# A change to a kernel

A Trainium2 kernel in Tile. Each change is traced through the code before it is run; then its result is given, and at the end why.

## The inputs

From the reference program:

~~~python
D_MODEL = 1024
BATCH = 1
SEQ = 256
DEPTH = 2
CHUNK = 64
Q_BLOCK = 128
N_MIXERS = 2
EPS = 1e-6
MLA_HEADS = 16
MLA_NOPE = 64
MLA_ROPE = 32
MLA_V = 64
MLA_Q_LORA = 384
MLA_KV_LORA = 256
MLA_IN = MLA_Q_LORA + MLA_KV_LORA + MLA_ROPE
ROPE_THETA = 10000.0
SSM_EXPAND = 2
D_INNER = SSM_EXPAND * D_MODEL
SSM_HEADDIM = 64
SSM_HEADS = D_INNER // SSM_HEADDIM
SSM_GROUPS = 4
SSM_HPG = SSM_HEADS // SSM_GROUPS
SSM_STATE = 128
SSM_CONV = 4
SSM_CHUNK = CHUNK
CONV_DIM = D_INNER + 2 * SSM_GROUPS * SSM_STATE
SSM_IN = D_INNER + CONV_DIM + SSM_HEADS
D_FF = 2816
N_EXPERTS = 8
TOP_K = 2
D_EXPERT = 2816
kernel_name = "hybrid_mla_mamba2_moe_adaln_stream"
~~~

The reference program's inputs, by name, type and shape:

~~~text
x: float32 [1, 256, 1024]
c: float32 [1, 1024]
positions: int32 [1, 256]
ada_w: float32 [2, 1024, 6144]
ada_b: float32 [2, 6144]
norm_g: float32 [2, 2, 1024]
mla_w_in: float32 [1, 1024, 672]
mla_q_norm: float32 [1, 384]
mla_kv_norm: float32 [1, 256]
mla_w_uq: float32 [1, 384, 1536]
mla_w_ukv: float32 [1, 256, 2048]
mla_w_out: float32 [1, 1024, 1024]
ssm_w_in: float32 [1, 1024, 5152]
ssm_conv_w: float32 [1, 4, 3072]
ssm_conv_b: float32 [1, 3072]
ssm_dt_bias: float32 [1, 32]
ssm_a_log: float32 [1, 32]
ssm_d: float32 [1, 32]
ssm_norm: float32 [1, 2048]
ssm_w_out: float32 [1, 2048, 1024]
ffn_w_gate: float32 [1, 1024, 2816]
ffn_w_up: float32 [1, 1024, 2816]
ffn_w_down: float32 [1, 2816, 1024]
moe_w_router: float32 [1, 1024, 8]
moe_w_gate: float32 [1, 8, 1024, 2816]
moe_w_up: float32 [1, 8, 1024, 2816]
moe_w_down: float32 [1, 8, 2816, 1024]
final_norm: float32 [1024]
~~~

## The kernel

This version passes the check below. Parts that the changes do not touch are left out, as marked.

~~~python
import math
from contextlib import ExitStack
import numpy as np
import concourse.bass as bass
import concourse.tile as tile
from concourse import mybir
from concourse.bass import ds
from concourse._compat import with_exitstack
F32 = mybir.dt.float32
F32R = mybir.dt.float32r
I32 = mybir.dt.int32
U32 = mybir.dt.uint32
AF = mybir.ActivationFunctionType
ALU = mybir.AluOpType
AX = mybir.AxisListType
PSUM = bass.MemoryType.PSUM
P = 128
S = 256
D = 1024
DC = D // P
EPS = 1e-6
NH, NOPE, ROPE, VD = 16, 64, 32, 64
QL, KVL = 384, 256
DFF = 2816
DI = 2048
SH, SHD, SG, SN = 32, 64, 4, 128
HPG = SH // SG
NE = 8
ATT_SCALE = (NOPE + ROPE) ** -0.5
NEG = -1.0e30
MAGIC = 12582912.0
C_ID, C_V, C_U, C_IOTA, C_FREQ, C_SIGN = 0, 128, 256, 384, 512, 513
NCONST = 514
def const_array():
    a = np.zeros((P, NCONST), np.float32)
    k = np.arange(P)[:, None]
    j = np.arange(P)[None, :]
    a[:, C_ID:C_ID + P] = k == j
    a[:, C_V:C_V + P] = k > j
    a[:, C_U:C_U + P] = k <= j
    a[:, C_IOTA:C_IOTA + P] = j
    freq = (10000.0 ** (-np.arange(0, ROPE, 2) / ROPE)).astype(np.float32)
    a[:, C_FREQ] = freq[np.arange(P) % 16]
    a[:, C_SIGN] = np.where(np.arange(P) % 32 < 16, -1.0, 1.0)
    return a
def rows(ap, n, off=0):
    return bass.AP(tensor=ap.tensor, offset=ap.offset + off, ap=[[P, n], [1, P]])
def bcast(ap, n, off=0, parts=P):
    return bass.AP(tensor=ap.tensor, offset=ap.offset + off, ap=[[0, parts], [1, n]])
@with_exitstack
def body(ctx: ExitStack, tc, x, c, positions, ada_w, ada_b, norm_g,
         mla_w_in, mla_q_norm, mla_kv_norm, mla_w_uq, mla_w_ukv, mla_w_out,
         ssm_w_in, ssm_conv_w, ssm_conv_b, ssm_dt_bias, ssm_a_log, ssm_d, ssm_norm, ssm_w_out,
         ffn_w_gate, ffn_w_up, ffn_w_down,
         moe_w_router, moe_w_gate, moe_w_up, moe_w_down, final_norm, consts, out,
         dbg=None, stop=None):
    nc = tc.nc
    V, A, PE, G, SP = nc.vector, nc.scalar, nc.tensor, nc.gpsimd, nc.sync
    def mark(name, ap):
        if dbg is not None and name in dbg:
            SP.dma_start(dbg[name], ap)
    per = ctx.enter_context(tc.tile_pool(name="per", bufs=1, side="left"))
    rawp = ctx.enter_context(tc.tile_pool(name="rawp", bufs=8, side="left"))
    hlp = ctx.enter_context(tc.tile_pool(name="hlp", bufs=4, side="left"))
    xctx = ctx.enter_context(ExitStack())
    px = xctx.enter_context(tc.tile_pool(name="px", bufs=1, side="right"))
    dctx = ctx.enter_context(ExitStack())
    pd = dctx.enter_context(tc.tile_pool(name="pd", bufs=1, side="right"))
    nrm = dctx.enter_context(tc.tile_pool(name="nrm", bufs=2, side="right"))
    def scoped(ectx, name, bufs=1, side="right"):
        return ectx.enter_context(tc.tile_pool(name=name, bufs=bufs, side=side, reuse_waits="tile"))
    banks = {}
    def psum(ectx, **tags):
        pool = ectx.enter_context(tc.tile_pool(name="ps" + "_".join(tags), bufs=1, space=PSUM, reuse_waits="tile"))
        banks.clear()
        banks.update({t: (pool, t, n) for t, n in tags.items()})
    def pt(tag):
        pool, tag, n = banks[tag]
        return pool.tile([P, 512], F32, tag=tag, name=tag, bufs=n)
    def raw(n):
        t = rawp.tile([P, 2048], F32, tag="raw", name="raw")
        return t[:, :n]
    def load(ap, k):
        n = ap.shape[1]
        t = raw(k * n).rearrange("p (k n) -> p k n", k=k)
        SP.dma_start(t, ap.rearrange("(k p) n -> p k n", p=P))
        return t
    def load8(ap):
        return [load(ap[h * 512:(h + 1) * 512, :], 4) for h in range(2)]
    def hilo(n):
        hi = hlp.tile([P, 1024], F32R, tag="whi", name="whi")
        lo = hlp.tile([P, 1024], F32R, tag="wlo", name="wlo")
        return hi[:, :n], lo[:, :n]
    def split(hi, lo, src):
        A.copy(hi, src)
        V.tensor_sub(lo, src, hi)
    def parts(w):
        k, n = w.shape[1], w.shape[2]
        step = min(k, 1024 // n)
        res = []
        for k0 in range(0, k, step):
            hi, lo = hilo(step * n)
            hi = hi.rearrange("p (k n) -> p k n", k=step)
            lo = lo.rearrange("p (k n) -> p k n", k=step)
            split(hi, lo, w[:, k0:k0 + step, :])
            res += [(hi[:, i, :], lo[:, i, :]) for i in range(step)]
        return res
    def unit8(w, c0, n):
        return parts(w[0][:, :, c0:c0 + n]) + parts(w[1][:, :, c0:c0 + n])
    def cols(ws, sl):
        return [(hi[:, sl], lo[:, sl]) for hi, lo in ws]
    pctx = ctx.enter_context(ExitStack())
    psum(pctx, mm=5, n=2, m=1)
    cT = pd.tile([P, DC], F32, name="cT")
    SP.dma_start(cT, c.rearrange("o (k p) -> p (o k)", p=P))
    cond = pd.tile([P, DC], F32, name="cond")
    A.activation(cond, cT, AF.Silu)
    ones = per.tile([P, P], F32, name="ones")
    g2row = per.tile([P, D], F32, name="g2row")
    V.memset(ones, 1.0)
    eps_t = per.tile([P, 1], F32, name="eps_t")
    V.memset(eps_t, EPS)
    halfpi = per.tile([P, 1], F32, name="halfpi")
    V.memset(halfpi, math.pi / 2)
    cst = per.tile([P, NCONST], F32, name="cst")
    ident = cst[:, C_ID:C_ID + P]
    vecs = pd.tile([P, 3, P], F32, name="vecs")
    vecT = pd.tile([P, 3, P], F32, name="vecT")
    mod = pd.tile([P, 2, 48], F32, name="mod")
    def vec_block(b, n):
        ps = pt("n")
        PE.transpose(ps[:, :n], vecs[:n, b, :], ident[:n, :n])
        V.tensor_copy(vecT[:, b, :n], ps[:, :n])
    def ada_unit(i, u, keep=None, between=None):
        w = load8(ada_w[i, :, u * 512:(u + 1) * 512])
        if between is not None:
            between()
        acc = nrm.tile([P, 512], F32, tag="acc", name="acc") if keep is None else keep
        V.tensor_scalar(acc, w[0][:, 0, :], cond[:, 0:1], None, op0=ALU.mult)
        for k in range(1, DC):
            V.scalar_tensor_tensor(acc, w[k // 4][:, k % 4, :], cond[:, k:k + 1], acc, op0=ALU.mult, op1=ALU.add)
        if keep is not None:
            return
        ps = pt("m")
        for m in range(4):
            PE.matmul(ps[:, m:m + 1], acc[:, m * P:(m + 1) * P], ones[:, 0:1], start=True, stop=True)
        V.tensor_add(mod[:, i, 4 * u:4 * u + 4], ps[:, :4], vecT[:, 0, 48 * i + 4 * u:48 * i + 4 * u + 4])
    gsc = pd.tile([P, 2, 2, DC], F32, name="gsc")
    def make_gsc(i, t):
        sc = mod[:, i, 24 * t + 8:24 * t + 16]
        g = vecT[:, 0, 96 + 16 * i + 8 * t:96 + 16 * i + 8 * t + 8]
        V.scalar_tensor_tensor(gsc[:, i, t, :], sc, 1.0, g, op0=ALU.add, op1=ALU.mult)
    hT_hi = pd.tile([P, DC, S], F32R, name="hT_hi")
    hT_lo = pd.tile([P, DC, S], F32R, name="hT_lo")
    def rstd_of(src, nch, scale):
        ps = pt("n")
        for k in range(nch):
            sq = nrm.tile([P, S], F32, tag="sq", name="sq")
            A.activation(sq, src(k), AF.Square)
            PE.matmul(ps[:, :S], ones, sq, start=(k == 0), stop=(k == nch - 1))
        r = nrm.tile([P, S], F32, tag="rstd", name="rstd")
        A.activation(r, ps[:, :S], AF.Sqrt, bias=eps_t, scale=scale)
        V.reciprocal(r, r)
        return r
    def normmod(i, t):
        r = rstd_of(lambda k: xT[:, k, :], DC, 1.0 / D)
        for k in range(DC):
            g, sh = gsc[:, i, t, k:k + 1], mod[:, i, 24 * t + k:24 * t + k + 1]
            tt = nrm.tile([P, S], F32, tag="tt", name="tt")
            V.scalar_tensor_tensor(tt, xT[:, k, :], g, r, op0=ALU.mult, op1=ALU.mult)
            A.activation(hT_hi[:, k, :], tt, AF.Identity, bias=sh)
            V.scalar_tensor_tensor(hT_lo[:, k, :], tt, sh, hT_hi[:, k, :], op0=ALU.add, op1=ALU.subtract)
    def mm3(ps, pairs, first=True, last=True, skip=False):
        n = len(pairs)
        for i, ((whi, wlo), (ahi, alo)) in enumerate(pairs):
            PE.matmul(ps, whi, ahi, start=(first and i == 0), stop=False, skip_group_check=skip)
            PE.matmul(ps, whi, alo, start=False, stop=False, skip_group_check=skip)
            PE.matmul(ps, wlo, ahi, start=False, stop=(last and i == n - 1), skip_group_check=skip)
    def kouter(regions, act):
        n = len(act)
        for k in range(n):
            for ps, first, ws, sl in regions:
                mm3(ps, [((ws[k][0][:, sl], ws[k][1][:, sl]), act[k])], first=first and k == 0,
                    last=k == n - 1, skip=True)
    def halves(ps, ws):
        return [(ps[:, t * S:(t + 1) * S], t == 0, ws, slice(t * 128, (t + 1) * 128)) for t in range(2)]
    def resid(ps, k, i, t):
        V.scalar_tensor_tensor(xT[:, k, :], ps, mod[:, i, 24 * t + 16 + k:24 * t + 17 + k], xT[:, k, :],
                               op0=ALU.mult, op1=ALU.add)
    xT = px.tile([P, DC, S], F32, name="xT")
    with ExitStack() as ictx:
        x_in = scoped(ictx, "xin").tile([P, 2, D], F32, name="x_in")
        def x_load():
            SP.dma_start(x_in, x[0].rearrange("(j p) d -> p j d", p=P))
        def vec_load():
            SP.dma_start(cst, consts)
            SP.dma_start(vecs[0:96, 0, :], rows(ada_b, 96))
            SP.dma_start(vecs[96:128, 0, :], rows(norm_g, 32))
            SP.dma_start(vecs[0:3, 2, :], rows(mla_q_norm, 3))
            SP.dma_start(vecs[3:5, 2, :], rows(mla_kv_norm, 2))
            SP.dma_start(vecs[5:21, 2, :], rows(ssm_norm, 16))
            vec_block(0, 128)
            vec_block(2, 21)
        ada_unit(0, 0, between=vec_load)
        ada_unit(0, 1, between=x_load)
        for q in range(4):
            ps = pt("n")
            for i in range(4):
                cc, j = 2 * q + i // 2, i % 2
                PE.transpose(ps[:, i * P:(i + 1) * P], x_in[:, j, cc * P:(cc + 1) * P], ident)
            A.copy(xT[:, 2 * q:2 * q + 2, :], ps.rearrange("p (a s) -> p a s", a=2))
        ada_unit(0, 2)
        ada_unit(0, 3)
    make_gsc(0, 0)
    with ExitStack() as lctx:
        mp = scoped(lctx, "mla")
        mctx = lctx.enter_context(ExitStack())
        mi = scoped(mctx, "mlap")
        pos_i = nrm.tile([P, S], I32, tag="sq", name="pos_i")
        SP.dma_start(pos_i, bcast(positions, S))
        ct = mp.tile([P, S], F32, name="ct")
        st = mp.tile([P, S], F32, name="st")
        ang = nrm.tile([P, S], F32, tag="tt", name="ang")
        kk = nrm.tile([P, S], F32, tag="rstd", name="kk")
        V.tensor_copy(ang, pos_i)
        V.tensor_scalar(ang, ang, cst[:, C_FREQ:C_FREQ + 1], None, op0=ALU.mult)
        V.tensor_scalar(kk, ang, 1.0 / (2 * math.pi), None, op0=ALU.mult)
        V.tensor_scalar(kk, kk, MAGIC, None, op0=ALU.add)
        V.tensor_scalar(kk, kk, MAGIC, None, op0=ALU.subtract)
        pieces, rest = [], 2 * math.pi
        for bits in (5, 17, 26, None):
            v = rest if bits is None else math.floor(rest * 2 ** bits) / 2 ** bits
            pieces.append(v)
            rest -= v
        for v in pieces:
            V.scalar_tensor_tensor(ang, kk, -v, ang, op0=ALU.mult, op1=ALU.add)
        V.tensor_scalar(ang, ang, 3.1415925, -3.1415925, op0=ALU.min, op1=ALU.max)
        A.activation(st, ang, AF.Sin)
        V.tensor_scalar(st, st, cst[:, C_SIGN:C_SIGN + 1], None, op0=ALU.mult)
        V.scalar_tensor_tensor(kk, ang, -1.0, ang, op0=ALU.mult, op1=ALU.max)
        A.activation(ct, kk, AF.Sin, bias=halfpi, scale=-1.0)
        mark("ct", ct)
        mark("st", st)
        qT = mp.tile([98, NH, S], F32, name="qT")
        kT = mp.tile([98, NH, S], F32, name="kT")
        G.memset(qT[96:98], 0.0)
        G.memset(qT[96:98, :, 128:192], 1.0)
        G.memset(qT[96:97, :, 128:192], 0.0)
        G.memset(qT[96:97, :, 0:64], 1.0)
        G.memset(kT[96:98], 0.0)
        G.memset(kT[96:98, :, 192:256], NEG)
        G.memset(kT[96:97, :, 192:256], 0.0)
        G.memset(kT[96:97, :, 64:128], NEG)
        normmod(0, 0)
        mark("h", hT_hi.bitcast(F32))
        act = [(hT_hi[:, k, :], hT_lo[:, k, :]) for k in range(DC)]
        wkv = [load(mla_w_in[0, h * 512:(h + 1) * 512, QL:QL + KVL + ROPE], 4) for h in range(2)]
        wq = [load(mla_w_in[0, h * 512:(h + 1) * 512, 0:QL], 4) for h in range(2)]
        ws = []
        for k0, n in ((0, 3), (3, 1), (4, 3), (7, 1)):
            hi, lo = hilo(n * 320)
            hi = hi.rearrange("p (k n) -> p k n", k=n)
            lo = lo.rearrange("p (k n) -> p k n", k=n)
            for d0, s0, m in ((0, 0, 288), (288, 272, 16), (304, 256, 16)):
                split(hi[:, :, d0:d0 + m], lo[:, :, d0:d0 + m], wkv[k0 // 4][:, k0 % 4:k0 % 4 + n, s0:s0 + m])
            ws += [(hi[:, i, :], lo[:, i, :]) for i in range(n)]
        pr = mi.tile([P, 5, S], F32, name="pr")
        ps, ps2 = pt("mm"), pt("mm")
        kouter(halves(ps, ws) + [(ps2[:64, :S], True, ws, slice(256, 320))], act)
        A.copy(pr[:, 3:5, :], ps.rearrange("p (t s) -> p t s", t=2))
        t1 = mi.tile([32, S], F32, name="t1")
        t2 = mi.tile([32, S], F32, name="t2")
        V.tensor_mul(t1, ps2[0:32, :S], ct[0:32, :])
        V.tensor_mul(t2, ps2[32:64, :S], st[32:64, :])
        V.tensor_add(kT[64:96, 0, :], t1, t2)
        for h0, n in ((1, 1), (2, 2), (4, 4), (8, 8)):
            G.tensor_copy(kT[64:96, h0:h0 + n, :], kT[64:96, 0:n, :])
        def latent(k0, n, g0):
            r = rstd_of(lambda k: pr[:, k0 + k, :], n, 1.0 / (n * P))
            hi = mi.tile([P, n, S], F32R, name=f"lat_hi{k0}")
            lo = mi.tile([P, n, S], F32R, name=f"lat_lo{k0}")
            for k in range(n):
                g = vecT[:, 2, g0 + k:g0 + k + 1]
                nt = nrm.tile([P, S], F32, tag="tt", name="nt")
                V.scalar_tensor_tensor(nt, pr[:, k0 + k, :], g, r, op0=ALU.mult, op1=ALU.mult)
                split(hi[:, k, :], lo[:, k, :], nt)
            return [(hi[:, k, :], lo[:, k, :]) for k in range(n)]
        ckv = latent(3, 2, 3)
        ws = parts(wq[0]) + parts(wq[1])
        ps, ps2 = pt("mm"), pt("mm")
        for reg, k in ((ps[:, 0:S], 0), (ps[:, S:2 * S], 1), (ps2[:, 0:S], 2)):
            mm3(reg, list(zip(cols(ws, slice(k * P, (k + 1) * P)), act)))
            A.copy(pr[:, k, :], reg)
        v_sb = mp.tile([P, 2, NH * VD], F32, name="v_sb")
        wh = [load(mla_w_ukv[0, k * P:(k + 1) * P, :], 1)[:, 0, :].rearrange("p (h n) -> p h n", h=NH)
              for k in range(2)]
        for part in range(2):
            ws = []
            for k in range(2):
                hi, lo = hilo(1024)
                split(hi.rearrange("p (h n) -> p h n", h=NH), lo.rearrange("p (h n) -> p h n", h=NH),
                      wh[k][:, :, part * 64:part * 64 + 64])
                ws.append((hi, lo))
            if part == 0:
                for t in range(8):
                    ps = pt("mm")
                    sl = slice(t * 128, (t + 1) * 128)
                    mm3(ps[:, :S], list(zip(cols(ws, sl), ckv)))
# ... lines 309 to 317 left out
        cq = latent(0, 3, 0)
        for b in range(2):
            for i in range(2):
                wh = load(mla_w_uq[0, :, (2 * b + i) * 384:(2 * b + i + 1) * 384], 3)
                wh = wh.rearrange("p k (h n) -> p k h n", h=4)
                hi, lo = hilo(3 * 256)
                hi = hi.rearrange("p (k h n) -> p k h n", k=3, h=4)
                lo = lo.rearrange("p (k h n) -> p k h n", k=3, h=4)
                split(hi, lo, wh[:, :, :, 0:64])
                h0 = b * 8 + i * 4
                for t in range(2):
                    ps = pt("mm")
                    mm3(ps[:, :S], [((hi[:, k, 2 * t:2 * t + 2, :], lo[:, k, 2 * t:2 * t + 2, :]), cq[k])
                                    for k in range(3)])
                    A.copy(qT[0:64, h0 + 2 * t, :], ps[0:64, :S])
                    V.tensor_copy(qT[0:64, h0 + 2 * t + 1, :], ps[64:128, :S])
                hi, lo = hilo(3 * 256)
                hi = hi.rearrange("p (z k h n) -> p z k h n", z=2, k=3, h=4)
                lo = lo.rearrange("p (z k h n) -> p z k h n", z=2, k=3, h=4)
                for zz, d0, m, s0 in ((0, 0, 32, 64), (1, 0, 16, 80), (1, 16, 16, 64)):
                    split(hi[:, zz, :, :, d0:d0 + m], lo[:, zz, :, :, d0:d0 + m], wh[:, :, :, s0:s0 + m])
                sums = []
                for zz, tab in ((0, ct), (1, st)):
                    ps = pt("mm")
                    mm3(ps[:, :S], [((hi[:, zz, k], lo[:, zz, k]), cq[k]) for k in range(3)])
                    tt = mi.tile([P, S], F32, tag=f"qr{zz}", name="qr", bufs=2)
                    V.tensor_mul(tt, ps[:, :S], tab)
                    sums.append(tt)
                V.tensor_add(sums[0], sums[0], sums[1])
                for q in range(4):
                    A.copy(qT[64:96, h0 + q, :], sums[0][32 * q:32 * q + 32, :])
        mark("qT", qT)
        mark("kT", kT)
        mark("v", v_sb)
        mctx.close()
        pctx.close()
        psum(lctx, y=2, sc=2, tp=2, o=1, m=1)
        mw = scoped(lctx, "mlaw", 2)
        wo = load8(mla_w_out[0, :, 0:512]), load8(mla_w_out[0, :, 512:1024])
        oT_hi, oT_lo = hT_hi, hT_lo
        yps = [pt("y") for _ in range(2)]
        for hp in range(NH // 2):
            if hp % 2 == 0:
                ws = parts(wo[0][hp // 4][:, hp % 4:hp % 4 + 2, :])
            ops = pt("o")
            for h2 in range(2):
# ... lines 364 to 367 left out
                mx = mw.tile([P, 2], F32, tag="mx", name="mx")
# ... lines 369 to 371 left out
                pe = mw.tile([P, 384], F32, tag="pe", name="pe", bufs=3)
                sm = mw.tile([P, 2], F32, tag="sm", name="sm")
# ... lines 374 to 383 left out
                pT = mw.tile([P, 384], F32, tag="pT", name="pT", bufs=3)
# ... lines 385 to 388 left out
                PE.matmul(ops[r0:r0 + 64, 128:256], v_sb[:, 0, vs], pT[:, 128:256], start=True, stop=False)
                PE.matmul(ops[r0:r0 + 64, 128:256], v_sb[:, 1, vs], pT[:, 256:384], start=False, stop=True)
            split(oT_hi[:, hp, :], oT_lo[:, hp, :], ops[:, :S])
            kk = hp % 2
            for m in range(4):
                sl = slice(m * P, (m + 1) * P)
                mm3(yps[m // 2][:, (m % 2) * S:(m % 2 + 1) * S],
                    [((ws[kk][0][:, sl], ws[kk][1][:, sl]), (oT_hi[:, hp, :], oT_lo[:, hp, :]))],
                    first=(hp == 0 and m % 2 == 0), last=(hp == NH // 2 - 1), skip=True)
            if hp < 6:
                ada_unit(0, 4 + hp)
        make_gsc(0, 1)
        for m in range(4):
            resid(yps[m // 2][:, (m % 2) * S:(m % 2 + 1) * S], m, 0, 0)
        act = [(oT_hi[:, k, :], oT_lo[:, k, :]) for k in range(DC)]
        for u in range(2):
            ws = unit8(wo[1], u * 256, 256)
            ps = pt("sc")
            for t in range(2):
                mm3(ps[:, t * S:(t + 1) * S], list(zip(cols(ws, slice(t * P, (t + 1) * P)), act)))
            for t in range(2):
                resid(ps[:, t * S:(t + 1) * S], 4 + 2 * u + t, 0, 0)
    mark("x1", xT)
    if stop == "mla":
        return
    with ExitStack() as lctx:
        fw = scoped(lctx, "ffn", 2)
        psum(lctx, y=4, gu=3, m=1)
        banks["n"] = banks["m"]
        normmod(0, 1)
        act = [(hT_hi[:, k, :], hT_lo[:, k, :]) for k in range(DC)]
        yps = [pt("y") for _ in range(4)]
        nsl = (DFF + 511) // 512
        def ffn_gu(s):
            n = min(512, DFF - 512 * s)
            wg = load8(ffn_w_gate[0, :, s * 512:s * 512 + n])
            wu = load8(ffn_w_up[0, :, s * 512:s * 512 + n])
            ahi = fw.tile([P, 4, S], F32R, tag="ahi", name="ahi")
            alo = fw.tile([P, 4, S], F32R, tag="alo", name="alo")
            for u in range(n // 256):
                pg, pu = pt("gu"), pt("gu")
                wgs = unit8(wg, u * 256, 256)
                if s == 0 and u == 0:
                    wus = unit8(wu, u * 256, 256)
                    kouter(halves(pg, wgs) + halves(pu, wus), act)
                else:
                    kouter(halves(pg, wgs), act)
                    wus = unit8(wu, u * 256, 256)
                    kouter(halves(pu, wus), act)
                sg = fw.tile([P, 512], F32, tag="sg", name="sg")
                A.activation(sg, pg, AF.Silu)
                V.tensor_mul(sg, sg, pu)
                a2 = sg.rearrange("p (t s) -> p t s", t=2)
                split(ahi[:, 2 * u:2 * u + 2, :], alo[:, 2 * u:2 * u + 2, :], a2)
            return ahi, alo, n // P
        def ffn_down(s, ahi, alo, nch):
            last = s == nsl - 1
            for u in range(nch // 2):
                r0 = s * 512 + u * 256
                ws = parts(load(ffn_w_down[0, r0:r0 + 256, :], 2))
                for m in range(DC):
                    sl = slice(m * 128, (m + 1) * 128)
                    for k in range(2):
                        kk = 2 * u + k
                        mm3(yps[m // 2][:, (m % 2) * S:(m % 2 + 1) * S],
                            [((ws[k][0][:, sl], ws[k][1][:, sl]), (ahi[:, kk, :], alo[:, kk, :]))],
                            first=(s == 0 and kk == 0 and m % 2 == 0),
                            last=(last and kk == nch - 1), skip=True)
        def last_gate(u):
            acc = nrm.tile([P, 512], F32, tag="acc", name="acc")
            ada_unit(1, u, keep=acc)
            sl = slice((u - 10) * 512, (u - 9) * 512)
            ps = pt("m")
            PE.matmul(ps, ones, acc, start=True, stop=True)
            V.tensor_add(g2row[:, sl], ps, g2row[:, sl])
        SP.dma_start(g2row, bcast(ada_b, D, off=2 * 6 * D - D))
        todo = [(0, 10), (0, 11)] + [(1, u) for u in range(12)]
        prev = None
        for s in range(nsl):
            cur = ffn_gu(s)
            if prev is not None:
                ffn_down(s - 1, *prev)
            prev = cur
# ... lines 472 to 484 left out
    with ExitStack() as lctx:
        psum(lctx, y=4, s=2, **{"in": 2})
# ... lines 487 to 493 left out
        hcol = sp1.tile([32, 4], F32, name="hcol")
        SP.dma_start(hcol[:, 0:1], ssm_dt_bias.rearrange("o h -> h o"))
        SP.dma_start(hcol[:, 1:2], ssm_a_log.rearrange("o h -> h o"))
        d_bc = sp1.tile([P, SH], F32, name="d_bc")
        SP.dma_start(d_bc, bcast(ssm_d, SH))
        vec_block(1, 120)
        dcol = sp1.tile([P, 16], F32, name="dcol")
        dv = d_bc.rearrange("p (c t) -> p c t", t=2)
        V.tensor_copy(dcol[0:64, :], dv[0:64, :, 0])
        V.tensor_copy(dcol[64:128, :], dv[64:128, :, 1])
        A.activation(hcol[:, 2:3], hcol[:, 1:2], AF.Exp)
        V.tensor_scalar(hcol[:, 2:3], hcol[:, 2:3], -1.0, None, op0=ALU.mult)
        vr = sp1.tile([P, P], F32R, name="vr")
        V.tensor_copy(vr, cst[:, C_V:C_V + P])
        onesr = sp1.tile([P, P], F32R, name="onesr")
        V.tensor_copy(onesr, ones)
        umask = cst[:, C_U:C_U + P]
        normmod(1, 0)
        act = [(hT_hi[:, k, :], hT_lo[:, k, :]) for k in range(DC)]
        wr = load(ssm_w_in[0, :, 5120:5152], DC)
        wb = load8(ssm_w_in[0, :, 4096:4608])
        wdt = parts(wr)
        wb0 = unit8(wb, 0, 256)
        ps, psb0 = pt("in"), pt("in")
        kouter(halves(psb0, wb0) + [(ps[:32, :S], True, wdt, slice(0, 32))], act)
        dd = sp2.tile([64, S], F32, name="dd")
        xb = sp2.tile([32, S], F32, name="xb")
        e = sp2.tile([32, S], F32, name="e")
        z = sp2.tile([32, S], F32, name="z")
        w = sp2.tile([32, S], F32, name="w")
        q = sp2.tile([32, S], F32, name="q")
        V.tensor_scalar(xb, ps[:32, :S], hcol[:, 0:1], None, op0=ALU.add)
        V.scalar_tensor_tensor(e, xb, -1.0, xb, op0=ALU.mult, op1=ALU.max)
        A.activation(e, e, AF.Exp, scale=-1.0)
        V.tensor_scalar(z, e, 2.0, None, op0=ALU.add)
# ... lines 529 to 534 left out
        V.scalar_tensor_tensor(q, q, 1.0, z, op0=ALU.add, op1=ALU.mult)
        V.tensor_scalar(xb, xb, 0.0, None, op0=ALU.max)
# ... lines 537 to 539 left out
        dt_tok = sp1.tile([P, 2, 64], F32, name="dt_tok")
# ... lines 541 to 544 left out
        da_hi = sp1.tile([P, 2, SH], F32R, name="da_hi")
        da_lo = sp1.tile([P, 2, SH], F32R, name="da_lo")
        split(da_hi, da_lo, dt_tok[:, :, 32:64])
        tail = sp1.tile([P, SH], F32, name="tail")
# ... lines 549 to 552 left out
        def unit(w, u, evac, ps=None):
            if ps is None:
                ws = unit8(w, u * 256, 256)
                ps = pt("in")
                kouter(halves(ps, ws), act)
            for t in range(2):
                evac(2 * u + t, ps[:, t * S:(t + 1) * S])
        def conv(dst, ps, ch):
            cw = lambda j: vecT[:, 1, 24 * j + ch:24 * j + ch + 1]
            t = sc_.tile([P, S], F32, tag="cv", name="cv")
            A.activation(t, ps, AF.Identity, bias=vecT[:, 1, 96 + ch:97 + ch], scale=cw(3))
            for j in range(1, 4):
                V.scalar_tensor_tensor(t[:, j:], ps[:, :S - j], cw(3 - j), t[:, j:],
                                       op0=ALU.mult, op1=ALU.add)
            A.activation(dst, t, AF.Silu)
        bT = sp2.tile([P, SG, S], F32, name="bT")
        cmT = sp2.tile([P, SG, S], F32, name="cmT")
# ... lines 570 to 576 left out
        cb0 = sp1.tile([P, SG, S], F32, name="cb0")
        cb1 = sp1.tile([P, SG, P], F32, name="cb1")
# ... lines 579 to 587 left out
        def ssm_xdt(g, xg):
            xdt = sw.tile([P, 2, 512], F32, tag="xdt", name="xdt")
            for j in range(2):
                ps = pt("s")
                for t in range(4):
                    PE.transpose(ps[:, t * P:(t + 1) * P], xg[:, t, j * P:(j + 1) * P], ident)
                V.tensor_tensor(xdt[:, j, :].rearrange("p (h d) -> p h d", h=HPG),
                                ps.rearrange("p (h d) -> p h d", h=HPG),
                                dt_tok[:, j, HPG * g:HPG * g + HPG].unsqueeze(2).to_broadcast([P, HPG, SHD]),
                                ALU.mult)
            return xdt
        def ssm_decay(g):
            m0 = sw.tile([P, HPG, S], F32, tag="m0", name="m0", bufs=1)
            m1 = sw.tile([P, HPG, P], F32, tag="m1", name="m1", bufs=1)
            for q in range(2):
                h0 = HPG * g + 4 * q
                for j in range(2):
                    rs = []
                    for z, src in (("h", da_hi), ("l", da_lo)):
                        r = sw.tile([P, 4, P], F32R, tag="r" + z, name="r" + z)
# ... lines 608 to 627 left out
        def ssm_y(g, xg, zg, xdt, m0, m1):
# ... lines 629 to 643 left out
            yhi = sw.tile([P, 4, S], F32R, tag="yhi", name="yhi", bufs=1)
            ylo = sw.tile([P, 4, S], F32R, tag="ylo", name="ylo", bufs=1)
# ... lines 646 to 650 left out
        def ssm_out(g, u, yhi, ylo):
            r0 = g * 512 + u * 256
            ws = parts(load(ssm_w_out[0, r0:r0 + 256, :], 2))
            for m in range(DC):
                sl = slice(m * 128, (m + 1) * 128)
                for k in range(2):
                    kk = 2 * u + k
                    mm3(yps[m // 2][:, (m % 2) * S:(m % 2 + 1) * S],
                        [((ws[k][0][:, sl], ws[k][1][:, sl]), (yhi[:, kk, :], ylo[:, kk, :]))],
                        first=(g == 0 and kk == 0 and m % 2 == 0),
                        last=(g == SG - 1 and kk == 3), skip=True)
        prev = None
        for g in range(SG):
            xg = sw.tile([P, 4, S], F32, tag="xg", name="xg")
            zg = sw.tile([P, 4, S], F32, tag="zg", name="zg")
# ... lines 666 to 694 left out
    x_tok = ep.tile([P, 2, D], F32, name="x_tok")
    wrt = er.tile([P, DC, NE], F32, name="wrt")
    SP.dma_start(wrt, moe_w_router[0].rearrange("(k p) n -> p k n", p=P))
    wrt_hi = er.tile([P, DC, NE], F32R, name="wrt_hi")
    wrt_lo = er.tile([P, DC, NE], F32R, name="wrt_lo")
    split(wrt_hi, wrt_lo, wrt)
    ej = ep.tile([P, 2, S + 2 * NE], F32R, name="ej")
    zero = er.tile([P, 1], F32, name="zero")
# ... lines 703 to 707 left out
    ps = pt("t")
    mm3(ps[:NE, :S], [((wrt_hi[:, k, :], wrt_lo[:, k, :]), (hT_hi[:, k, :], hT_lo[:, k, :])) for k in range(DC)])
    lgT = er.tile([NE, S], F32, name="lgT")
    V.tensor_copy(lgT, ps[:NE, :S])
    lg = er.tile([P, 2, NE], F32, name="lg")
    ps = pt("t")
# ... lines 714 to 717 left out
    htok_hi = ep.tile([P, 2, D], F32R, name="htok_hi")
    htok_lo = ep.tile([P, 2, D], F32R, name="htok_lo")
# ... lines 720 to 726 left out
    top = er.tile([P, 2, 8], F32, name="top")
    tix = er.tile([P, 2, 8], U32, name="tix")
    tif = er.tile([P, 2, 8], F32, name="tif")
    wts = er.tile([P, 2, 4], F32, name="wts")
    m12 = er.tile([P, 2, 2, NE], F32, name="m12")
    sel = ep.tile([P, 2, NE], F32, name="sel")
    gates = ep.tile([P, 2, NE], F32, name="gates")
    pos = ep.tile([P, 2, NE], F32, name="pos")
# ... lines 735 to 753 left out
    ps = pt("t")
# ... lines 755 to 758 left out
    V.tensor_scalar(pos, pos, 1.0, None, op0=ALU.subtract)
# ... lines 760 to 762 left out
    ew = scoped(ctx, "moew", 2, "left")
    def slots(dst, posc):
        for j in range(2):
            V.tensor_scalar(dst[:, j, :], iota, posc(j), None, op0=ALU.is_equal)
    def gather(sel2, n):
        hi = ew.tile([P, 2, DC, P], F32R, tag="xe_hi", name="xe_hi")
        lo = ew.tile([P, 2, DC, P], F32R, tag="xe_lo", name="xe_lo")
        for cc in range(DC):
            ps = pt("t")
            for z, src in ((0, htok_hi), (1, htok_lo)):
                for j in range(2):
                    PE.matmul(ps[:, z * 256:z * 256 + n * P], src[:, j, cc * P:(cc + 1) * P],
                              sel2[:, j, :, :], start=(j == 0), stop=(j == 1))
            A.copy(hi[:, :n, cc, :], ps[:, :n * P].rearrange("p (e s) -> p e s", e=n))
            V.tensor_copy(lo[:, :n, cc, :], ps[:, 256:256 + n * P].rearrange("p (e s) -> p e s", e=n))
        return hi, lo
    SL = ((0, 1024), (1024, 1024), (2048, 768))
    class Expert:
        def __init__(self, wg, wu, wd, pe, gcol, xhi, xlo):
            self.wg, self.wu, self.wd, self.pe, self.gcol = wg, wu, wd, pe, gcol
            self.xhi, self.xlo = xhi, xlo
            self.acc, self.a, self.at = {}, {}, {}
        def prep(self):
            ps = pt("t")
            n = S + 2 * NE
            for j in range(2):
                PE.matmul(ps[:, :n], self.pe[:, j, :], ej[:, j, :], start=(j == 0), stop=(j == 1))
            self.pT = ew.tile([P, S], F32R, tag="peT", name="peT")
            A.copy(self.pT, ps[:, :S])
            self.gs = ew.tile([P, 1], F32, tag="gs", name="gs")
            self.gcol(self.gs, ps[:, S:S + 2 * NE].rearrange("p (z e) -> p z e", z=2))
        def stream(self, which, s):
            w = self.wg if which == "g" else self.wu
            c0, n = SL[s]
            acc = [pt("a") for _ in range(2)]
            for u in range(4):
                wr = load(w[u * 256:u * 256 + 256, c0:c0 + n], 2)
                ws = parts(wr)
                for k in range(2):
                    kk = 2 * u + k
                    self.acc3(acc, n, self.xhi[:, kk, :], self.xlo[:, kk, :], *ws[k],
                              kk == 0, kk == DC - 1)
            self.acc[which, s] = acc
        @staticmethod
        def acc3(banks, n, ahi, alo, whi, wlo, first, last):
            for a, w, f, l in ((ahi, whi, first, False), (ahi, wlo, False, False), (alo, whi, False, last)):
                for b in range((n + 511) // 512):
                    m = min(512, n - 512 * b)
                    PE.matmul(banks[b][:, :m], a, w[:, b * 512:b * 512 + m], start=f, stop=l)
        def silu(self, s):
            n = SL[s][1]
            self.sg = ew.tile([P, 1024], F32, tag="sg", name="sg")
            for b, bank in enumerate(self.acc["g", s]):
                m = min(512, n - 512 * b)
                A.activation(self.sg[:, b * 512:b * 512 + m], bank[:, :m], AF.Silu)
        def mul(self, s):
            n = SL[s][1]
            for b, bank in enumerate(self.acc["u", s]):
                m = min(512, n - 512 * b)
                sl = slice(b * 512, b * 512 + m)
                V.tensor_mul(self.sg[:, sl], self.sg[:, sl], bank[:, :m])
            self.a[s] = self.sg
        def tr(self, s):
            n = SL[s][1] // P
            self.at[s] = []
            for q in range(0, n, 4):
                m = min(4, n - q)
                hi = ew.tile([P, 4, P], F32R, tag="at_hi", name="at_hi")
                lo = ew.tile([P, 4, P], F32R, tag="at_lo", name="at_lo")
# ... lines 832 to 837 left out
        def down(self, s):
            c0, n = SL[s]
            if s == 0:
                self.y = [pt("y") for _ in range(2)]
            for q in range(0, n // P, 2):
                ws = parts(load(self.wd[c0 + q * P:c0 + (q + 2) * P, :], 2))
                for k in range(2):
                    kk = q + k
                    self.acc3(self.y, D, *self.at[s][kk], *ws[k],
                              c0 + kk == 0, c0 // P + kk == DFF // P - 1)
        def scatter(self):
            yg = ew.tile([P, D], F32, tag="sg", name="yg")
            yhi = ew.tile([P, D], F32R, tag="yhi", name="yhi", bufs=1)
            ylo = ew.tile([P, D], F32R, tag="ylo", name="ylo", bufs=1)
# ... lines 852 to 864 left out
    for e in range(NE):
        if e % 2 == 0:
            psel = ew.tile([P, 2, 2, P], F32R, tag="psel", name="psel")
# ... lines 868 to 870 left out
        if e == 0:
# ... lines 872 to 877 left out
            cmx = ep.tile([P, 1], F32, name="cmx")
            cnt_i = ep.tile([P, 1], I32, name="cnt_i")
# ... lines 880 to 885 left out
            fn_row = ep.tile([P, D], F32, name="fn_row")
# ... lines 887 to 919 left out
    with tc.If(count > P):
        pos2 = ep.tile([P, 2, NE], F32, name="pos2")
        V.tensor_scalar(pos2, pos, float(P), None, op0=ALU.subtract)
        ecur = ep.tile([P, 1], F32, name="ecur")
        V.memset(ecur, 0.0)
        with tc.For_i(0, NE, 1) as ei:
            pick = ew.tile([P, NE], F32, tag="pick", name="pick")
            pcur = ew.tile([P, 2, NE + 1], F32, tag="pcur", name="pcur")
            V.tensor_scalar(pick, iota8, ecur, None, op0=ALU.is_equal)
            psel = ew.tile([P, 2, 2, P], F32R, tag="psel", name="psel")
# ... lines 930 to 935 left out
            def gcol(dst, src):
                gm = ew.tile([P, 2, NE], F32, tag="gm", name="gm")
                V.tensor_mul(gm, src, pick.unsqueeze(1).to_broadcast([P, 2, NE]))
                V.reduce_sum(dst, gm, axis=AX.XY)
# ... lines 940 to 954 left out
    ssq = ep.tile([P, 2], F32, name="ssq")
    for j in range(2):
        ot = ew.tile([P, D], F32, tag="sg", name="ot")
# ... lines 958 to 963 left out
_INS = ["x", "c", "positions", "ada_w", "ada_b", "norm_g",
# ... lines 965 to 968 left out
def kernel(**inputs):
# ... lines 970 to 974 left out
    for name, a in given:
        arrays[f"in_{name}_dram"] = a
        args.append(nc.dram_tensor(f"in_{name}_dram", a.shape, mybir.dt.from_np(a.dtype),
                                   kind="ExternalInput").ap())
    args.append(nc.dram_tensor("out_0_dram", (1, S, D), F32, kind="ExternalOutput").ap())
# ... lines 980 to 984 left out
~~~

## The check

Each version is built for the chip and then run in the instruction-level simulator with its race detector on. The run must end, and the outputs must be finite and agree with the reference within bounds. A version can fail by a data race, a semaphore race, a deadlock, NaN or inf, wrong values, a read of memory that it has not written, or a refusal by the build. The simulator fills memory that was never written with NaN and refuses most reads of bytes that still belong to an earlier tile. Tile gives a tile its slot at its first write; tiles of one tag take their slots in the order in which the code first writes them, while other ready work may be reordered; a deadlock over slots is found when the kernel is built.

## Change 1, to the kernel above

~~~diff
--- before.py
+++ after.py
@@ -29,8 +29,8 @@
 ATT_SCALE = (NOPE + ROPE) ** -0.5
 NEG = -1.0e30
 MAGIC = 12582912.0
-C_ID, C_V, C_U, C_IOTA, C_FREQ, C_SIGN = 0, 128, 256, 384, 512, 513
-NCONST = 514
+C_ID, C_V, C_U, C_IOTA, C_ROT, C_FREQ = 0, 128, 256, 384, 512, 640
+NCONST = 641
 def const_array():
     a = np.zeros((P, NCONST), np.float32)
     k = np.arange(P)[:, None]
@@ -41,7 +41,8 @@
     a[:, C_IOTA:C_IOTA + P] = j
     freq = (10000.0 ** (-np.arange(0, ROPE, 2) / ROPE)).astype(np.float32)
     a[:, C_FREQ] = freq[np.arange(P) % 16]
-    a[:, C_SIGN] = np.where(np.arange(P) % 32 < 16, -1.0, 1.0)
+    rot = np.arange(P) ^ 16
+    a[rot, C_ROT + np.arange(P)] = np.where(np.arange(P) % 32 < 16, -1.0, 1.0)
     return a
 def rows(ap, n, off=0):
     return bass.AP(tensor=ap.tensor, offset=ap.offset + off, ap=[[P, n], [1, P]])
@@ -131,25 +132,31 @@
         ps = pt("n")
         PE.transpose(ps[:, :n], vecs[:n, b, :], ident[:n, :n])
         V.tensor_copy(vecT[:, b, :n], ps[:, :n])
-    def ada_unit(i, u, keep=None, between=None):
-        w = load8(ada_w[i, :, u * 512:(u + 1) * 512])
-        if between is not None:
-            between()
-        acc = nrm.tile([P, 512], F32, tag="acc", name="acc") if keep is None else keep
-        V.tensor_scalar(acc, w[0][:, 0, :], cond[:, 0:1], None, op0=ALU.mult)
+    def ada_load(i, u):
+        return load8(ada_w[i, :, u * 512:(u + 1) * 512])
+    def ada_sum(w, acc):
+        A.activation(acc, w[0][:, 0, :], AF.Copy, scale=cond[:, 0:1])
         for k in range(1, DC):
             V.scalar_tensor_tensor(acc, w[k // 4][:, k % 4, :], cond[:, k:k + 1], acc, op0=ALU.mult, op1=ALU.add)
-        if keep is not None:
-            return
+    def ada_unit(i, u, w=None, soon=False):
+        acc = nrm.tile([P, 512], F32, tag="acc", name="acc")
+        ada_sum(ada_load(i, u) if w is None else w, acc)
         ps = pt("m")
         for m in range(4):
-            PE.matmul(ps[:, m:m + 1], acc[:, m * P:(m + 1) * P], ones[:, 0:1], start=True, stop=True)
-        V.tensor_add(mod[:, i, 4 * u:4 * u + 4], ps[:, :4], vecT[:, 0, 48 * i + 4 * u:48 * i + 4 * u + 4])
+            PE.transpose(ps[:, m * P:(m + 1) * P], acc[:, m * P:(m + 1) * P], ident)
+        dst = mod[:, i, 4 * u:4 * u + 4]
+        if soon:
+            V.reduce_sum(dst, ps.rearrange("p (m k) -> p m k", m=4), axis=AX.X)
+        else:
+            for m in range(4):
+                A.activation(acc[:, m * P:(m + 1) * P], ps[:, m * P:(m + 1) * P], AF.Copy,
+                             accum_out=dst[:, m:m + 1])
+        V.tensor_add(dst, dst, vecT[:, 0, 48 * i + 4 * u:48 * i + 4 * u + 4])
     gsc = pd.tile([P, 2, 2, DC], F32, name="gsc")
-    def make_gsc(i, t):
-        sc = mod[:, i, 24 * t + 8:24 * t + 16]
-        g = vecT[:, 0, 96 + 16 * i + 8 * t:96 + 16 * i + 8 * t + 8]
-        V.scalar_tensor_tensor(gsc[:, i, t, :], sc, 1.0, g, op0=ALU.add, op1=ALU.mult)
+    def make_gsc(i, t, k0=0, k1=DC):
+        sc = mod[:, i, 24 * t + 8 + k0:24 * t + 8 + k1]
+        g = vecT[:, 0, 96 + 16 * i + 8 * t + k0:96 + 16 * i + 8 * t + k1]
+        V.scalar_tensor_tensor(gsc[:, i, t, k0:k1], sc, 1.0, g, op0=ALU.add, op1=ALU.mult)
     hT_hi = pd.tile([P, DC, S], F32R, name="hT_hi")
     hT_lo = pd.tile([P, DC, S], F32R, name="hT_lo")
     def rstd_of(src, nch, scale):
@@ -162,9 +169,11 @@
         A.activation(r, ps[:, :S], AF.Sqrt, bias=eps_t, scale=scale)
         V.reciprocal(r, r)
         return r
-    def normmod(i, t):
-        r = rstd_of(lambda k: xT[:, k, :], DC, 1.0 / D)
-        for k in range(DC):
+    def x_rstd():
+        return rstd_of(lambda k: xT[:, k, :], DC, 1.0 / D)
+    def normmod(i, t, r=None, ks=range(DC)):
+        r = x_rstd() if r is None else r
+        for k in ks:
             g, sh = gsc[:, i, t, k:k + 1], mod[:, i, 24 * t + k:24 * t + k + 1]
             tt = nrm.tile([P, S], F32, tag="tt", name="tt")
             V.scalar_tensor_tensor(tt, xT[:, k, :], g, r, op0=ALU.mult, op1=ALU.mult)
@@ -188,36 +197,68 @@
         V.scalar_tensor_tensor(xT[:, k, :], ps, mod[:, i, 24 * t + 16 + k:24 * t + 17 + k], xT[:, k, :],
                                op0=ALU.mult, op1=ALU.add)
     xT = px.tile([P, DC, S], F32, name="xT")
-    with ExitStack() as ictx:
-        x_in = scoped(ictx, "xin").tile([P, 2, D], F32, name="x_in")
-        def x_load():
-            SP.dma_start(x_in, x[0].rearrange("(j p) d -> p j d", p=P))
-        def vec_load():
-            SP.dma_start(cst, consts)
-            SP.dma_start(vecs[0:96, 0, :], rows(ada_b, 96))
-            SP.dma_start(vecs[96:128, 0, :], rows(norm_g, 32))
-            SP.dma_start(vecs[0:3, 2, :], rows(mla_q_norm, 3))
-            SP.dma_start(vecs[3:5, 2, :], rows(mla_kv_norm, 2))
-            SP.dma_start(vecs[5:21, 2, :], rows(ssm_norm, 16))
-            vec_block(0, 128)
-            vec_block(2, 21)
-        ada_unit(0, 0, between=vec_load)
-        ada_unit(0, 1, between=x_load)
+    act = [(hT_hi[:, k, :], hT_lo[:, k, :]) for k in range(DC)]
+    with ExitStack() as lctx:
+        mp = scoped(lctx, "mla")
+        mctx = lctx.enter_context(ExitStack())
+        mi = scoped(mctx, "mlap")
+        def win_load(k0, n):
+            return load(mla_w_in[0, k0 * P:(k0 + n) * P, :], n)
+        aw = {0: ada_load(0, 0)}
+        SP.dma_start(cst[:, 0:P], consts[:, 0:P])
+        x_in = load(x[0], 2)
+        aw[2] = ada_load(0, 2)
+        SP.dma_start(vecs[0:96, 0, :], rows(ada_b, 96))
+        SP.dma_start(vecs[96:128, 0, :], rows(norm_g, 32))
+        SP.dma_start(vecs[0:3, 2, :], rows(mla_q_norm, 3))
+        SP.dma_start(vecs[3:5, 2, :], rows(mla_kv_norm, 2))
+        SP.dma_start(vecs[5:21, 2, :], rows(ssm_norm, 16))
+        win = [win_load(0, 3)]
+        aw[1] = ada_load(0, 1)
+        aw[3] = ada_load(0, 3)
+        win += [win_load(3, 3), win_load(6, 2)]
+        pos_i = nrm.tile([P, S], I32, tag="sq", name="pos_i")
+        SP.dma_start(pos_i, bcast(positions, S))
+        SP.dma_start(cst[:, P:], consts[:, P:])
+        ada_unit(0, 0, aw[0], soon=True)
         for q in range(4):
             ps = pt("n")
             for i in range(4):
                 cc, j = 2 * q + i // 2, i % 2
                 PE.transpose(ps[:, i * P:(i + 1) * P], x_in[:, j, cc * P:(cc + 1) * P], ident)
             A.copy(xT[:, 2 * q:2 * q + 2, :], ps.rearrange("p (a s) -> p a s", a=2))
-        ada_unit(0, 2)
-        ada_unit(0, 3)
-    make_gsc(0, 0)
-    with ExitStack() as lctx:
-        mp = scoped(lctx, "mla")
-        mctx = lctx.enter_context(ExitStack())
-        mi = scoped(mctx, "mlap")
-        pos_i = nrm.tile([P, S], I32, tag="sq", name="pos_i")
-        SP.dma_start(pos_i, bcast(positions, S))
+        r = x_rstd()
+        vec_block(0, 128)
+        vec_block(2, 21)
+        ada_unit(0, 2, aw[2], soon=True)
+        make_gsc(0, 0, 0, 4)
+        normmod(0, 0, r, range(4))
+        ps_kv, ps_rq, ps_q = pt("mm"), pt("mm"), pt("mm")
+        def win_parts(k):
+            hi, lo = hilo(672)
+            split(hi, lo, win[k // 3][:, k % 3, :])
+            return hi, lo
+        def win_regions(ws):
+            kv = halves(ps_kv, None)
+            kv = [(ps, f, slice(QL + sl.start, QL + sl.stop)) for ps, f, _, sl in kv]
+            rq = [(ps_rq[:, 0:S], True, slice(2 * P, 3 * P)), (ps_rq[:32, S:2 * S], False, slice(QL + KVL, QL + KVL + ROPE))]
+            qq = [(ps_q[:, 0:S], True, slice(0, P)), (ps_q[:, S:2 * S], False, slice(P, 2 * P))]
+            return kv, rq, qq
+        def win_mm(k, w, regions):
+            for ps, f, sl in regions:
+                mm3(ps, [((w[0][:, sl], w[1][:, sl]), act[k])], first=f and k == 0, last=k == DC - 1, skip=True)
+        kv, rq, qq = win_regions(None)
+        for k in range(4):
+            win_mm(k, win_parts(k), kv + rq + qq)
+        ada_unit(0, 1, aw[1], soon=True)
+        ada_unit(0, 3, aw[3], soon=True)
+        make_gsc(0, 0, 4, 8)
+        normmod(0, 0, r, range(4, 8))
+        mark("h", hT_hi.bitcast(F32))
+        ws = [win_parts(k) for k in range(4, 8)]
+        for reg in (kv, rq, qq):
+            for k in range(4, 8):
+                win_mm(k, ws[k - 4], reg)
         ct = mp.tile([P, S], F32, name="ct")
         st = mp.tile([P, S], F32, name="st")
         ang = nrm.tile([P, S], F32, tag="tt", name="ang")
@@ -236,7 +277,6 @@
             V.scalar_tensor_tensor(ang, kk, -v, ang, op0=ALU.mult, op1=ALU.add)
         V.tensor_scalar(ang, ang, 3.1415925, -3.1415925, op0=ALU.min, op1=ALU.max)
         A.activation(st, ang, AF.Sin)
-        V.tensor_scalar(st, st, cst[:, C_SIGN:C_SIGN + 1], None, op0=ALU.mult)
         V.scalar_tensor_tensor(kk, ang, -1.0, ang, op0=ALU.mult, op1=ALU.max)
         A.activation(ct, kk, AF.Sin, bias=halfpi, scale=-1.0)
         mark("ct", ct)
@@ -251,30 +291,20 @@
         G.memset(kT[96:98, :, 192:256], NEG)
         G.memset(kT[96:97, :, 192:256], 0.0)
         G.memset(kT[96:97, :, 64:128], NEG)
-        normmod(0, 0)
-        mark("h", hT_hi.bitcast(F32))
-        act = [(hT_hi[:, k, :], hT_lo[:, k, :]) for k in range(DC)]
-        wkv = [load(mla_w_in[0, h * 512:(h + 1) * 512, QL:QL + KVL + ROPE], 4) for h in range(2)]
-        wq = [load(mla_w_in[0, h * 512:(h + 1) * 512, 0:QL], 4) for h in range(2)]
-        ws = []
-        for k0, n in ((0, 3), (3, 1), (4, 3), (7, 1)):
-            hi, lo = hilo(n * 320)
-            hi = hi.rearrange("p (k n) -> p k n", k=n)
-            lo = lo.rearrange("p (k n) -> p k n", k=n)
-            for d0, s0, m in ((0, 0, 288), (288, 272, 16), (304, 256, 16)):
-                split(hi[:, :, d0:d0 + m], lo[:, :, d0:d0 + m], wkv[k0 // 4][:, k0 % 4:k0 % 4 + n, s0:s0 + m])
-            ws += [(hi[:, i, :], lo[:, i, :]) for i in range(n)]
         pr = mi.tile([P, 5, S], F32, name="pr")
-        ps, ps2 = pt("mm"), pt("mm")
-        kouter(halves(ps, ws) + [(ps2[:64, :S], True, ws, slice(256, 320))], act)
-        A.copy(pr[:, 3:5, :], ps.rearrange("p (t s) -> p t s", t=2))
-        t1 = mi.tile([32, S], F32, name="t1")
-        t2 = mi.tile([32, S], F32, name="t2")
-        V.tensor_mul(t1, ps2[0:32, :S], ct[0:32, :])
-        V.tensor_mul(t2, ps2[32:64, :S], st[32:64, :])
-        V.tensor_add(kT[64:96, 0, :], t1, t2)
-        for h0, n in ((1, 1), (2, 2), (4, 4), (8, 8)):
-            G.tensor_copy(kT[64:96, h0:h0 + n, :], kT[64:96, 0:n, :])
+        A.copy(pr[:, 3:5, :], ps_kv.rearrange("p (t s) -> p t s", t=2))
+        A.copy(pr[:, 2, :], ps_rq[:, 0:S])
+        A.copy(pr[:, 0:2, :], ps_q.rearrange("p (t s) -> p t s", t=2))
+        def rope(src, n):
+            tr = mi.tile([P, S], F32, tag="tr", name="tr", bufs=2)[:n]
+            t1 = mi.tile([P, S], F32, tag="t1", name="t1", bufs=2)[:n]
+            t2 = mi.tile([P, S], F32, tag="t2", name="t2", bufs=2)[:n]
+            A.copy(tr, src)
+            ps = pt("mm")
+            PE.matmul(ps[:n, :S], cst[:n, C_ROT:C_ROT + n], tr, start=True, stop=True)
+            V.tensor_mul(t1, tr, ct[:n, :])
+            V.tensor_mul(t2, ps[:n, :S], st[:n, :])
+            return t1, t2
         def latent(k0, n, g0):
             r = rstd_of(lambda k: pr[:, k0 + k, :], n, 1.0 / (n * P))
             hi = mi.tile([P, n, S], F32R, name=f"lat_hi{k0}")
@@ -286,11 +316,10 @@
                 split(hi[:, k, :], lo[:, k, :], nt)
             return [(hi[:, k, :], lo[:, k, :]) for k in range(n)]
         ckv = latent(3, 2, 3)
-        ws = parts(wq[0]) + parts(wq[1])
-        ps, ps2 = pt("mm"), pt("mm")
-        for reg, k in ((ps[:, 0:S], 0), (ps[:, S:2 * S], 1), (ps2[:, 0:S], 2)):
-            mm3(reg, list(zip(cols(ws, slice(k * P, (k + 1) * P)), act)))
-            A.copy(pr[:, k, :], reg)
+        t1, t2 = rope(ps_rq[:32, S:2 * S], 32)
+        V.tensor_add(kT[64:96, 0, :], t1, t2)
+        for h0, n in ((1, 1), (2, 2), (4, 4), (8, 8)):
+            G.tensor_copy(kT[64:96, h0:h0 + n, :], kT[64:96, 0:n, :])
         v_sb = mp.tile([P, 2, NH * VD], F32, name="v_sb")
         wh = [load(mla_w_ukv[0, k * P:(k + 1) * P, :], 1)[:, 0, :].rearrange("p (h n) -> p h n", h=NH)
               for k in range(2)]
@@ -331,21 +360,16 @@
                                     for k in range(3)])
                     A.copy(qT[0:64, h0 + 2 * t, :], ps[0:64, :S])
                     V.tensor_copy(qT[0:64, h0 + 2 * t + 1, :], ps[64:128, :S])
-                hi, lo = hilo(3 * 256)
-                hi = hi.rearrange("p (z k h n) -> p z k h n", z=2, k=3, h=4)
-                lo = lo.rearrange("p (z k h n) -> p z k h n", z=2, k=3, h=4)
-                for zz, d0, m, s0 in ((0, 0, 32, 64), (1, 0, 16, 80), (1, 16, 16, 64)):
-                    split(hi[:, zz, :, :, d0:d0 + m], lo[:, zz, :, :, d0:d0 + m], wh[:, :, :, s0:s0 + m])
-                sums = []
-                for zz, tab in ((0, ct), (1, st)):
-                    ps = pt("mm")
-                    mm3(ps[:, :S], [((hi[:, zz, k], lo[:, zz, k]), cq[k]) for k in range(3)])
-                    tt = mi.tile([P, S], F32, tag=f"qr{zz}", name="qr", bufs=2)
-                    V.tensor_mul(tt, ps[:, :S], tab)
-                    sums.append(tt)
-                V.tensor_add(sums[0], sums[0], sums[1])
+                hi, lo = hilo(3 * 128)
+                hi = hi.rearrange("p (k h n) -> p k h n", k=3, h=4)
+                lo = lo.rearrange("p (k h n) -> p k h n", k=3, h=4)
+                split(hi, lo, wh[:, :, :, 64:96])
+                ps = pt("mm")
+                mm3(ps[:, :S], [((hi[:, k], lo[:, k]), cq[k]) for k in range(3)])
+                t1, t2 = rope(ps[:, :S], P)
+                V.tensor_add(t1, t1, t2)
                 for q in range(4):
-                    A.copy(qT[64:96, h0 + q, :], sums[0][32 * q:32 * q + 32, :])
+                    A.copy(qT[64:96, h0 + q, :], t1[32 * q:32 * q + 32, :])
         mark("qT", qT)
         mark("kT", kT)
         mark("v", v_sb)
@@ -400,7 +424,6 @@
         make_gsc(0, 1)
         for m in range(4):
             resid(yps[m // 2][:, (m % 2) * S:(m % 2 + 1) * S], m, 0, 0)
-        act = [(oT_hi[:, k, :], oT_lo[:, k, :]) for k in range(DC)]
         for u in range(2):
             ws = unit8(wo[1], u * 256, 256)
             ps = pt("sc")
@@ -416,7 +439,6 @@
         psum(lctx, y=4, gu=3, m=1)
         banks["n"] = banks["m"]
         normmod(0, 1)
-        act = [(hT_hi[:, k, :], hT_lo[:, k, :]) for k in range(DC)]
         yps = [pt("y") for _ in range(4)]
         nsl = (DFF + 511) // 512
         def ffn_gu(s):
@@ -456,7 +478,7 @@
                             last=(last and kk == nch - 1), skip=True)
         def last_gate(u):
             acc = nrm.tile([P, 512], F32, tag="acc", name="acc")
-            ada_unit(1, u, keep=acc)
+            ada_sum(ada_load(1, u), acc)
             sl = slice((u - 10) * 512, (u - 9) * 512)
             ps = pt("m")
             PE.matmul(ps, ones, acc, start=True, stop=True)
@@ -509,7 +531,6 @@
         V.tensor_copy(onesr, ones)
         umask = cst[:, C_U:C_U + P]
         normmod(1, 0)
-        act = [(hT_hi[:, k, :], hT_lo[:, k, :]) for k in range(DC)]
         wr = load(ssm_w_in[0, :, 5120:5152], DC)
         wb = load8(ssm_w_in[0, :, 4096:4608])
         wdt = parts(wr)
~~~

### Trace

1. Hunks in order.
 - Constants: `C_SIGN` goes, `C_ROT` at 512..639, `C_FREQ` 640, `NCONST` 641. `cst` grows by 127 fp32 columns.
 - `ada_unit` is split into `ada_load`, `ada_sum` and a transpose-and-reduce into bank `m`. `make_gsc` and `normmod` take ranges, and `x_rstd` is new.
 - Prologue: `xin` pool gone, `x_in` in tag `raw`, loads issued early, `pos_i` (tag `sq`) early, `vec_load` dissolved, `win` loads whole rows of 672, three `mm` banks held.
 - The `st` sign multiply is gone. `rope` uses tags `tr`, `t1`, `t2` and one `mm` bank.
 - `wkv`/`wq` blocks, the `qr` tiles and repeated `act` lists are gone. `last_gate` uses `ada_sum`.

2. Rotation table. `a[rot, C_ROT + i]` with rot = i ^ 16 puts sign(i) at row i^16, column i. The matmul gives lhsT.T @ rhs, so out[i] = sign(i) * tr[i^16]. For i = 0 that is -tr[16], for i = 16 it is +tr[0], for i = 127 it is +tr[111]. This equals the old swapped weights times signed `st`. For n = 32, i^16 stays below 32, so `cst[:n, ...]` is closed. `C_FREQ` = 640 fits in 641 columns.

3. `raw` slots, 8 of them. `aw[0]` takes 2, `x_in` 1, `aw[2]` 2, `win[0]` 1, `aw[1]` 2: full. `aw[3]` takes two slots after `ada_sum` of unit 0, `win[1]` one after the x transposes or another release, `win[2]` one after part of `aw[2]` is summed. Can this cycle? The sum of unit 2 needs only `cond`, `aw[2]` and the second `acc` slot. None of these depends on `win[2]`, so no cycle follows. Sizes: 3*672 = 2016 and 2*1024 = 2048, both within 2048.

4. `pos_i` holds one of two `sq` slots until `V.tensor_copy(ang, pos_i)`. Eight `sq` tiles in `x_rstd` are then served by the other slot, each released by its matmul. Slots come from a free pool, so the tiles go one at a time through the remaining slot. `r` keeps one `rstd` slot through the second `normmod`; `kk` takes the other. No third is asked for in between.

5. `win` arithmetic. `win[k // 3][:, k % 3, :]`: k = 0 is win[0] row 0, k = 4 is win[1] row 1, k = 7 is win[2] row 1. Each row is K-tile k. `hilo(672)` fits 1024, and the four pairs of k = 4..7 fit `bufs=4`.
 In `ps_rq`, the k = 0 start matmul covers partitions 0..127 of the bank and clears its bits. The `[:32, S:2*S]` region then starts with `f` False and overwrites where bits are clear, then adds. The Trainium skill's PSUM page states exactly this idiom for disjoint columns. `ps_kv` and `ps_q` follow it too. Even with all three banks held, two of five `mm` are left for `rope`.

6. `ada_unit` values. Four transposes give ps[j, m*128+p] = acc[p, m*128+j], and the sum over p is the old matmul with ones. Its operands for the first call need checking: `ident` is `cst[:, 0:P]`, written by `SP.dma_start(cst[:, 0:P], consts[:, 0:P])` before the call. `acc` is written by `ada_sum`. `dst` is written by `V.reduce_sum(dst, ...)`. The remaining operand is `vecT`.

7. Who writes `vecT[:, 0, 0:4]` before `ada_unit(0, 0, aw[0], soon=True)` reads it? The only printed writer is `V.tensor_copy(vecT[:, b, :n], ps[:, :n])` in `vec_block`. Between `vecT = pd.tile(...)` and this call, the new prologue contains loads, five DMAs into `vecs`, and no `vec_block` call. The order is:
 `ada_unit(0, 0, aw[0], soon=True)`,
 the four x transpose groups,
 `r = x_rstd()`,
 `vec_block(0, 128)`.
 The first call ends in `V.tensor_add(dst, dst, vecT[:, 0, 48 * i + 4 * u:48 * i + 4 * u + 4])`, that is `vecT[:, 0, 0:4]`.

8. Could something still put the write first? Tile derives dependencies from the order in which the code makes the accesses. The add is traced first, so the later `tensor_copy` is a write after that read and is ordered behind it, never ahead. Before the change, `between=vec_load` ran `vec_block(0, 128)` inside `ada_unit(0, 0)` ahead of its add; the removed block took that order along. All printed lines involved are complete, so the read comes before any write of block 0 of the tile on every schedule. `vecT` has no slot at that point, or holds bytes never written.

9. If the read were let through, `mod[:, 0, 0:4]` would hold NaN and serve as `sh` in `normmod(0, 0, r, range(4))`. The read comes earlier than any output. Units 2, 1 and 3 come after `vec_block(0, 128)` and are sound: mod 8..11 feeds `make_gsc(0, 0, 0, 4)`, and 4..7 and 12..15 feed the second half.

10. Remaining places. `AF.Copy` with `scale=cond[:, 0:1]` is a per-partition scale, which the ScalarE page allows; any builder check on it is not visible. `accum_out` into `dst[:, m:m + 1]` writes SBUF. Its in-place output on `acc` follows the transpose that reads the same slice. `rope` reads a single PSUM operand per VectorE instruction, and its matmul takes `tr` from SBUF. `tr`, `t1`, `t2` at two buffers are 6 KiB, against 2 KiB of old `t1`, `t2` plus 4 KiB of `qr`, so space is unchanged there. `act` still names `hT_hi`/`hT_lo`, and `oT_hi, oT_lo = hT_hi, hT_lo`, so the dropped lists lose nothing.

11. Weighing. One fault is certain: the first `ada_unit` adds `vecT` before `vec_block(0, 128)` has written it. It is met as an unwritten read. Less likely faces of the same fault are NaN reported downstream, or a refusal by the build because the tile has no slot. Nothing else followed to a failure. The forecast is a read of never-written memory.

Verdict before the run: it reads memory that it has not written, or goes out of bounds (chance of passing: 3 in 100).

### Result

The version read memory that it had not written, or went out of bounds.

~~~text
RuntimeError: Attempt to read data for sbuf tensor vecT_89 (id: 14) accessed memory that's uninitialized
~~~

## Trying a fix

Step 7 found this fault. The message's `vecT_89` is the tile `vecT`, read by the closing `V.tensor_add` of `ada_unit(0, 0, aw[0], soon=True)`. The repair has to place `vec_block(0, 128)` ahead of that call; its five `vecs` loads and `ident` are already issued there. No other printed reader of block 0 precedes it.

~~~diff
--- before.py
+++ after.py
@@ -221,4 +221,5 @@
         SP.dma_start(pos_i, bcast(positions, S))
         SP.dma_start(cst[:, P:], consts[:, P:])
+        vec_block(0, 128)
         ada_unit(0, 0, aw[0], soon=True)
         for q in range(4):
@@ -229,5 +230,4 @@
             A.copy(xT[:, 2 * q:2 * q + 2, :], ps.rearrange("p (a s) -> p a s", a=2))
         r = x_rstd()
-        vec_block(0, 128)
         vec_block(2, 21)
         ada_unit(0, 2, aw[2], soon=True)
~~~

`vec_block(0, 128)` now writes all 128 columns of block 0 before the first add reads columns 0 to 3. It takes one `n` bank and frees it after its copy, needs no `raw` slot, and its loads precede the `aw[3]` load that waits for one, so no cycle arises. Counts and space are unchanged. The remaining risk is a second fault that the early stop hid, such as the values given by `accum_out` or the new rotation. Chance of passing: 85 in 100.

The patched version passed the check.

The run confirms that block 0 of `vecT` is written before its first read and that no hidden fault followed; the patched version was not run on a chip. The patch cures the fault and gives up only the late place of `vec_block(0, 128)`. In the cause, "its five `vecs` loads" is false: two of the five fill block 0, rows 0 to 95 and 96 to 127; the other three fill block 2.

## Why change 1 failed

Tile takes dependencies from the order in which the code makes the accesses, so a write traced after a read is ordered behind it and cannot supply it, however early its DMAs were issued. The old kernel called `vec_block(0, 128)` through `between=vec_load`, inside `ada_unit(0, 0)` and before its add.

By the code a chip would be harmed (not run): the add would take leftover SBUF bytes instead of `ada_b`, and `mod[:, 0, 0:4]` is the shift in the first `normmod`.

The trace in hindsight. The forecast was right. Step 7 decided it by asking who writes `vecT[:, 0, 0:4]` before the first add; step 8 closed the reordering escape. Step 8 left open "`vecT` has no slot at that point, or holds bytes never written"; the message, "memory that's uninitialized", shows the second. The `raw`, `sq` and `mm` slot arguments of steps 3 to 5 end in no deadlock, and the `AF.Copy` with a pointer scale in step 10 meets no refusal: the patched version keeps those lines and passes.

To carry over. When a prologue is reordered and a callback that filled a shared table is dissolved, find the first reader of that table in code order, helpers included, and confirm that its writing call is traced earlier.
